# A change to a kernel

A Trainium2 kernel in raw Bass for eight cores. Each change is traced through the code before it is run; then its result is given, and at the end why.

## The inputs

From the reference program:

~~~python
D_MODEL = 2048
BATCH = 8
SEQ = 2048
DEPTH = 1
N_META = 16
POOL_WIDTH = D_MODEL // 2
POOL_WINDOWS = (2, 4, 8, 16)
N_POOL_GROUPS = len(POOL_WINDOWS)
POOL_GROUP_DIM = POOL_WIDTH // N_POOL_GROUPS
CONV_WIDTH = D_MODEL // 2
CONV_KERNEL = 31
D_FF = 4 * D_MODEL
IN_COLS = POOL_WIDTH + 2 * CONV_WIDTH + 2 * D_MODEL
RMS_EPS = 1e-6
LN_EPS = 1e-5
def setup_inputs(seed: int = 0) -> dict:
    key = jax.random.key(seed)
    ks = jax.random.split(key, 24)
    f32 = jnp.float32
    n = lambda k, shape, s: jax.random.normal(k, shape, f32) * s
    gain = lambda k, shape: 1.0 + 0.05 * jax.random.normal(k, shape, f32)
    return {
        "x": jax.random.normal(ks[0], (BATCH, SEQ, D_MODEL), f32),
        "meta": n(ks[1], (N_META, D_MODEL), 1.0),
        "g_pre_mix": gain(ks[2], (DEPTH, D_MODEL)),
        "w_in": n(ks[3], (DEPTH, D_MODEL, IN_COLS), D_MODEL ** -0.5),
        "w_pool_grp": n(ks[4], (DEPTH, N_POOL_GROUPS, POOL_GROUP_DIM, POOL_GROUP_DIM), POOL_GROUP_DIM ** -0.5),
        "pool_scale": gain(ks[5], (DEPTH, POOL_WIDTH)),
        "w_pool_out": n(ks[6], (DEPTH, POOL_WIDTH, D_MODEL), POOL_WIDTH ** -0.5),
        "w_dw": n(ks[7], (DEPTH, CONV_KERNEL, CONV_WIDTH), CONV_KERNEL ** -0.5),
        "b_dw": n(ks[8], (DEPTH, CONV_WIDTH), 0.02),
        "conv_ln_g": gain(ks[9], (DEPTH, CONV_WIDTH)),
        "conv_ln_b": n(ks[10], (DEPTH, CONV_WIDTH), 0.02),
        "w_conv_out": n(ks[11], (DEPTH, CONV_WIDTH, D_MODEL), CONV_WIDTH ** -0.5),
        "w_o": n(ks[12], (DEPTH, D_MODEL, D_MODEL), D_MODEL ** -0.5),
        "g_post_mix": gain(ks[13], (DEPTH, D_MODEL)),
        "g_pre_mlp": gain(ks[14], (DEPTH, D_MODEL)),
        "w_up": n(ks[15], (DEPTH, D_MODEL, D_FF), D_MODEL ** -0.5),
        "w_down": n(ks[16], (DEPTH, D_FF, D_MODEL), D_FF ** -0.5),
        "g_post_mlp": gain(ks[17], (DEPTH, D_MODEL)),
    }
~~~

## The kernel

This version passes the check below. Parts that the changes do not touch are left out, as marked.

~~~python
import contextlib
import itertools
import numpy as np
import concourse.bass as bass
import concourse.mybir as mybir
# ... lines 6 to 11 stand in the diff
D = 2048
SEQ = 2048
NMETA = 16
CW = 1024
KCONV = 31
TP = 1024
NPASS = SEQ // TP
RMS_EPS = 1e-6
# ... lines 20 to 23 left out
class Counts:
    def __init__(self):
        self.now = {}
        self.value = {}
        self.strict = False
    def restart(self, strict):
        self.now = {}
        self.strict = strict
    def up(self, sem, *step):
        n = self.now.get(sem, 0) + 1
        self.now[sem] = n
        assert self.value.setdefault((sem,) + step, n) == n, (sem, step)
        return 1
    def at(self, sem, *step):
        if self.strict:
            return self.value[(sem,) + step]
        return self.value.get((sem,) + step, 1)
class Dry:
    def then_inc(self, sem, n):
        return self
    def wait_ge(self, sem, n):
        return self
    def step(self, *a, **k):
# ... lines 47 to 49 left out
def build_program():
    nc = bass.Bass("TRN2", target_bir_lowering=False, dynamic_dma_scratch_size=DMA_SCRATCH)
    def din(name, shape):
        return nc.dram_tensor(name, list(shape), F32, kind="ExternalInput").ap()
# ... lines 54 to 61 left out
    w_up_d = din("w_up", [32, 128, 4096])
    w_dn_d = din("w_dn", [32, 128, 4096])
    out_d = nc.dram_tensor("out", [16, 128, SEQ], F32, kind="ExternalOutput").ap()
    h_d = nc.dram_tensor("h_keep", [16, 128, SEQ], F32, kind="Internal").ap()
# ... lines 66 to 72 stand in the diff
    ptr = [SB_BASE]
    def room(nbytes):
        at = ptr[0]
        ptr[0] += (nbytes + 31) // 32 * 32
        return at
    cst = sb(room(344 * 4), [128, 344], F32, "cst")
    wdw = cst[:, 0:248]
    gpm, gpl, gqm, gql = (cst[:, 248 + 16 * i:264 + 16 * i] for i in range(4))
    psc, bdw, lng, lnb = (cst[:, 312 + 8 * i:320 + 8 * i] for i in range(4))
    ones_f = sb(room(512), [128, 128], F32, "ones")
    eps = sb(room(12), [128, 3], F32, "eps")
    halo_z = sb(room(480), [128, 8, 15], F32, "haloz")
    halo_a = sb(room(480), [128, 8, 30], BF16, "haloa")
    wgrp = sb(room(4096), [128, 4, 2, 256], BF16, "wgrp")
    R0 = room(4 * 8192)
    U0 = room(32768)
    F0 = room(65536)
    H0 = room(32768)
    A0 = room(8 * 1056 * 2)
    P0 = room(16384)
# ... lines 93 to 100 stand in the diff
    gsb = [sb(F0 + 32768 * h + 16384, [128, 16, 512], BF16, f"gsb{h}") for h in range(2)]
    hid = sb(H0, [128, 16, TP], BF16, "hid")
    cc = sb(H0, [128, 8, TP], F32, "cc")
    pB = [[sb(H0 + 4096 * j + 2048 * h, [128, 512], BF16, f"pB{j}_{h}") for j in range(8)] for h in range(2)]
    hsq = sb(H0, [128, 8, 512], F32, "hsq")
    vst = sb(H0 + 16384, [128, 2, TP], F32, "vst")
    sgst = sb(H0 + 24576, [128, 2, TP], F32, "sgst")
    aa = sb(A0, [128, 8, 1056], BF16, "aa")
    pA = sb(P0, [128, 8, TP], BF16, "pA")
    def piece(i, name):
        return sb(S0 + 2048 * i, [128, 512], F32, name)
    acs, acq = piece(0, "acs"), piece(1, "acq")
    csq = [piece(2 + i, f"csq{i}") for i in range(2)]
    sa = [[sb(U0 + 16384 * (1 - h) + 2048 * i, [128, 512], F32, f"sa{h}{i}") for i in range(8)] for h in range(2)]
    idle = piece(4, "idle")
    tb = [piece(6 + i, f"tb{i}") for i in range(2)]
# ... lines 117 to 122 stand in the diff
    x_r = [accY, accH]
    n_r = [r_o, piece(9, "rn1")]
    i_r = [r_o, piece(7, "ri1")]
    xsq0 = [accY, accH]
    metaT = sb(S0 + 2048, [128, 16, 16], F32, "metaT")
    msq = sb(S0 + 3072, [128, 16, 16], F32, "msq")
    vm = sb(S0, [128, 8, 16], F32, "vm")
# ... lines 130 to 143 left out
    IN_AT = {"z": 0, "v": 4, "g": 8, "ga": 12, "gb": 20}
    RAW, NEXT = FRONT[:3], FRONT[3:6]
    SUMS_AT, ROOT_AT = (15, 2), (15, 3)
    SQUARES_AT = {(3, 3): (0, 1), (8, 3): (2, 3), (12, 0): (4, 5), (15, 0): (6, 7)}
# ... lines 148 to 162 stand in the diff
        for h in range(2):
            for og in range(4):
                ahead += [(("po", s, h, og), w_half_d[og]), (("co", s, h, og), w_half_d[4 + og])]
            if h == 0:
                ahead += [(("wo", s, 0, t), w_half_d[8 + t]) for t in range(8)]
# ... lines 168 to 179 stand in the diff
            after_pool[tile_no["wo", s, 1, t]] = s
    def cols(s, h):
        return slice(s * TP + h * 512, s * TP + h * 512 + 512)
    def groups(s):
        if s + 1 < NPASS:
            return [(0, 0, 512), (1, 0, 512)]
        return [(0, 0, 512), (1, 0, 256), (1, 256, 256)]
    LAST = NPASS - 1
    T = Counts()
    BK = {}
    with contextlib.ExitStack() as es:
        def semaphore(name):
            return es.enter_context(nc.semaphore("s_" + name))
        mm_done, act_done, dve_done = semaphore("mm_done"), semaphore("act_done"), semaphore("dve_done")
        tile_in = [semaphore(f"tile{i}") for i in range(8)]
# ... lines 195 to 201 left out
        h_kept = [semaphore(f"h_kept{i}") for i in range(2)]
# ... lines 203 to 206 left out
        def bank_of(*step):
            return banks[BK.get(step, 0)]
# ... lines 209 to 212 left out
        def tensor(e):
# ... lines 214 to 222 left out
            def next_bank(step, by):
                i = ring[0] % 6
                ring[0] += 1
                return take(i, step, by)
            def arrive(name):
                i = tile_no[name]
                e.wait_ge(tile_in[slot_of[i]], 16 * slot_use[i])
                return slots[slot_of[i]]
            def leave(name):
                T.value[("mm", "tile", tile_no[name])] = T.now["mm"]
            def group(step, by, w, n, c0, nk, rhs, pace=None, cols_n=512):
                bk = next_bank(step, by)
                for k in range(nk):
                    if pace is not None:
                        pace(k)
                    inst = e.matmul(bk[:, 0:cols_n], lhsT=w[:, k * n + c0:k * n + c0 + 128], rhs=rhs(k), start=(k == 0),
                                    stop=(k == nk - 1))
                inst.then_inc(mm_done, T.up("mm", *step))
            def raw_tile(kind, h, w):
                steps = [(kind, 0, oc, h) for oc in range(2)]
                bks = [next_bank(step, "act" if h == 1 and kind != "z" else "dve") for step in steps]
                for k in range(16):
# ... lines 245 to 248 left out
                    for oc in range(2):
                        inst = e.matmul(bks[oc], lhsT=w[:, k * 256 + oc * 128:k * 256 + oc * 128 + 128], rhs=raw[:, k, :],
# ... lines 251 to 253 left out
            def meta_group(kind, j, w, c0, i):
                step = ("m" + kind, j)
                bk = take(6 + i, step, "act")
# ... lines 257 to 260 left out
            def ones_sum(step, acc, by, bk=6, n=512, c0=0):
                b = take(bk, step, by)
                e.matmul(b[:, c0:c0 + n], lhsT=ones_f, rhs=acc, start=True, stop=True).then_inc(
                    mm_done, T.up("mm", *step))
# ... lines 265 to 284 left out
            for s in range(NPASS):
# ... lines 286 to 313 left out
                def group_maps():
                    if s == 0:
                        e.wait_ge(wgrp_in, 16)
                    for g in range(4):
                        e.wait_ge(dve_done, T.at("dve", "dsb", s, 2 * g + 1))
                        for h in range(2):
                            for dj in range(2):
                                bk = next_bank(("grp", s, 2 * g + dj, h), "act")
                                for kc in range(2):
                                    inst = e.matmul(bk, lhsT=wgrp[:, g, kc, dj * 128:(dj + 1) * 128],
# ... lines 324 to 349 left out
                def convolved(h, pr):
                    w = arrive(("co", s, h, pr // 2))
                    for j in (2 * pr, 2 * pr + 1):
                        pace = None
                        if j == 0:
                            pace = lambda k: e.wait_ge(act_done, T.at("act", "pB", s, h, k))
# ... lines 356 to 358 left out
                def out_tile(h, t):
                    w = arrive(("wo", s, h, t))
                    for oc in range(2):
                        pace = None
                        if t == 0 and oc == 0:
                            pace = lambda k: e.wait_ge(dve_done, T.at("dve", "m", s, h, k))
# ... lines 365 to 383 left out
                def up_tile(q, t, halves):
                    w = arrive(("up", s, q, t))
                    for oc in range(2):
                        for h in halves:
                            pace = None
                            if q == 0 and t == 0 and oc == 0:
                                pace = lambda k: e.wait_ge(act_done, T.at("act", "u2", s, h, k))
                            group(("up", s, q, 2 * t + oc, h), "act", w, 256, oc * 128, 16, lambda k: U[:, h, k, :], pace)
                            if q == 0 and t == 0 and oc == 0 and h == 0:
                                e.wait_ge(dve_done, T.at("dve", "ay", s, 1, 15))
# ... lines 394 to 437 stand in the diff
                            e.wait_ge(dve_done, T.at("dve", "af", s, g - 1, 15))
                            ones_sum(("NF", s, g - 1), (accY, accH)[h0][:, d0:d0 + n0], "act", 6, n0)
            last = len(groups(LAST)) - 1
            h, c0, n = groups(LAST)[last]
            e.wait_ge(dve_done, T.at("dve", "af", LAST, last, 15))
            ones_sum(("NF", LAST, last), (accY, accH)[h][:, c0:c0 + n], "act", 6, n)
        def scalar(e):
            def root(step, dst, n=512, bias=eps[:, 0:1]):
                e.wait_ge(mm_done, T.at("mm", *step))
                e.activation(out=dst, in_=bank_of(*step)[:, 0:n], func=AF.Sqrt, scale=1.0 / D,
                             bias=bias).then_inc(act_done, T.up("act", *step))
            def x_square(h, k):
# ... lines 450 to 456 left out
                e.activation(out=dst, in_=F[:, h, k, :], func=AF.Square).then_inc(act_done, T.up("act", "q0", h, k))
            e.wait_ge(dve_done, T.at("dve", "consts"))
            e.wait_ge(cst_in, 16)
            def raw_u(k):
                e.activation(out=raw[:, k, :], in_=F[:, 0, k, :], func=AF.Copy, scale=gpm[:, k:k + 1]).then_inc(
# ... lines 462 to 471 left out
            e.activation(out=msq, in_=metaT, func=AF.Square).then_inc(act_done, T.up("act", "msq"))
            def in_evict(kind, s, j, h):
                e.wait_ge(mm_done, T.at("mm", kind, s, j, h))
                bk = bank_of(kind, s, j, h)
                half = slice(h * 512, (h + 1) * 512)
                if kind == "v":
                    if j >= 2:
                        e.wait_ge(dve_done, T.at("dve", "glu", s, j - 2))
                    e.activation(out=vst[:, j % 2, half], in_=bk, func=AF.Copy).then_inc(
# ... lines 481 to 505 left out
            def meta_evict(kind, j):
                e.wait_ge(mm_done, T.at("mm", "m" + kind, j))
                bk = bank_of("m" + kind, j)
# ... lines 509 to 531 left out
            def ln_silu(s, h, j):
                e.wait_ge(dve_done, T.at("dve", "lnscale", s, h, j))
                e.activation(out=pB[h][j], in_=cc[:, j, h * 512:(h + 1) * 512], func=AF.Silu, scale=lng[:, j:j + 1],
                             bias=lnb[:, j:j + 1]).then_inc(act_done, T.up("act", "pB", s, h, j))
            n_hq = 0
            for s in range(NPASS):
                def first_tap(j):
                    e.wait_ge(dve_done, T.at("dve", "ahalo", s, j if j < 4 else 7))
                    e.activation(out=cc[:, j, :], in_=aa[:, j, 0:TP], func=AF.Identity,
                                 scale=wdw[:, j * KCONV:j * KCONV + 1], bias=bdw[:, j:j + 1]).then_inc(
# ... lines 542 to 590 left out
                for kind, t in FRONT[6 if s == 0 else 0:]:
# ... lines 592 to 594 left out
                    for oc in range(2):
                        for h in range(2):
                            in_evict(kind, s, 2 * t + oc, h)
                            if gate:
                                at = (n_gate, 2 * oc + h)
                                for j in SQUARES_AT.get(at, ()):
                                    conv_square(s, 0, j)
                                if at == ROOT_AT:
                                    ln_root(s, 0)
                    if s == 0 and kind in ("v", "g", "z"):
# ... lines 605 to 611 stand in the diff
                    if (kind, t) == ("z", 3):
                        first_tap(2)
                        first_tap(3)
                    if gate and n_gate in (4, 6):
# ... lines 616 to 623 left out
                def y_evict(h, oc):
                    e.wait_ge(mm_done, T.at("mm", "y", s, h, oc))
                    if oc == 0:
                        e.wait_ge(dve_done, T.at("dve", "m", s, h, 15))
                    bk = bank_of("y", s, h, oc)
                    e.activation(out=F[:, h, oc, :], in_=bk, func=AF.Copy).then_inc(act_done, T.up("act", "yc", s, h, oc))
                    e.activation(out=bk, in_=bk, func=AF.Square).then_inc(act_done, T.up("act", "yq", s, h, oc))
                def mlp_in(h, k):
# ... lines 632 to 634 left out
                    e.activation(out=U[:, h, k, :], in_=F[:, h, k, :], func=AF.Copy, scale=gpl[:, k:k + 1]).then_inc(
                        act_done, T.up("act", "u2", s, h, k))
                def h_square(h, k, n):
                    if k == 0:
                        if h == 0:
                            e.wait_ge(mm_done, T.at("mm", "NO", s, 1))
                    elif n >= 3:
                        e.wait_ge(dve_done, T.at("dve", "hqn", s, n - 3))
                    e.activation(out=(accY, accH)[h] if k == 0 else hqs[n % 3], in_=F[:, h, k, :],
                                 func=AF.Square).then_inc(act_done, T.up("act", "hq", s, h, k))
                def relu(q, jj, h, n):
                    e.wait_ge(mm_done, T.at("mm", "up", s, q, jj, h))
                    if n >= NRS:
                        e.wait_ge(dve_done, T.at("dve", "rs", s, n - NRS))
                    e.activation(out=rs[n % NRS], in_=bank_of("up", s, q, jj, h), func=AF.Relu).then_inc(
                        act_done, T.up("act", "up", s, q, jj, h))
# ... lines 651 to 681 left out
                for i in range(16):
                    relu(0, i, 1, n)
                    n += 1
                    for c in range(2):
                        h_square(i // 8, 2 * (i % 8) + c, nq)
# ... lines 687 to 710 stand in the diff
                        for i in range(32):
                            h, k = i // 16, i % 16
                            r = rowX_no(s + 1, h, k)
                            e.wait_ge(rowX_in[r % 3], 16 * (r // 3 + 1))
                            if i > 0:
                                e.wait_ge(dve_done, T.at("dve", "a1", s + 1, (i - 1) // 16, (i - 1) % 16))
                            e.activation(out=banks[7], in_=rowX[r % 3], func=AF.Square).then_inc(
                                act_done, T.up("act", "q1", s + 1, h, k))
                for g, (h, c0, w) in enumerate(groups(s)):
                    for oc in range(16):
                        part = F[:, h, oc, c0:c0 + w]
                        e.wait_ge(dve_done, T.at("dve", "dn3", s, g, oc, "sum"))
                        e.activation(out=bank_of("dn3", s, g, oc)[:, 0:w], in_=part, func=AF.Square).then_inc(
                            act_done, T.up("act", "fq", s, g, oc))
                        if s == LAST:
                            e.activation(out=part, in_=part, func=AF.Copy, scale=gql[:, oc:oc + 1]).then_inc(
# ... lines 727 to 736 stand in the diff
            def inverse(r, *step):
                e.wait_ge(act_done, T.at("act", *step))
                e.reciprocal(out=r, in_=r).then_inc(dve_done, T.up("dve", "inv", *step))
                e.wait_ge(dve_done, T.at("dve", "inv", *step))
            e.memset(ones_f, 1.0)
            e.memset(eps[:, 0:1], RMS_EPS)
            e.memset(eps[:, 1:2], LN_EPS)
            e.memset(eps[:, 2:3], 4.0 * RMS_EPS ** 1.5)
            e.memset(halo_a, 0.0).then_inc(dve_done, T.up("dve", "consts"))
            def raw_u(k):
                e.wait_ge(x1_in[k // 4], 16)
                if k == 0:
                    e.wait_ge(mm_done, T.at("mm", "v", 0, 1, 0))
                e.tensor_scalar(out=raw[:, k, :], in0=F[:, 1, k, :], scalar1=gpm[:, k:k + 1], scalar2=None,
                                op0=ALU.mult).then_inc(dve_done, T.up("dve", "ux", 1, k))
            def x_sum(h, k):
                acc = xsq0[h]
# ... lines 754 to 757 left out
            def scaled(h, k):
                e.scalar_tensor_tensor(out=U[:, h, k, :], in0=F[:, h, k, :], scalar=gpm[:, k:k + 1], in1=i_r[h],
                                       op0=ALU.mult, op1=ALU.mult).then_inc(dve_done, T.up("dve", "u", 0, h, k))
            def raw_evict(kind, h):
                half = slice(h * 512, (h + 1) * 512)
                for j in range(2):
                    e.wait_ge(mm_done, T.at("mm", kind, 0, j, h))
# ... lines 765 to 769 left out
                    e.tensor_tensor(out=out, in0=bank_of(kind, 0, j, h), in1=i_r[h], op=ALU.mult).then_inc(
                        dve_done, T.up("dve", kind, 0, j, h))
            def raw_scaled(kind):
                held = vst if kind == "v" else sgst
                for j in range(2):
                    e.wait_ge(act_done, T.at("act", kind, 0, j, 1))
                    e.tensor_tensor(out=held[:, j, 512:1024], in0=held[:, j, 512:1024], in1=i_r[1], op=ALU.mult).then_inc(
# ... lines 777 to 827 left out
            for s in range(NPASS):
# ... lines 829 to 879 left out
                        e.wait_ge(mm_done, T.at("mm", "tile", tile_no["gb", 0, 2]))
# ... lines 881 to 972 left out
                def square_hid(q, jj, h, n):
                    e.wait_ge(act_done, T.at("act", "up", s, q, jj, h))
                    e.tensor_tensor(out=hid[:, jj, h * 512:(h + 1) * 512], in0=rs[n % NRS], in1=rs[n % NRS],
                                    op=ALU.mult).then_inc(dve_done, T.up("dve", "hid", s, q, jj, h))
                    T.value[("dve", "rs", s, n)] = T.now.get("dve", 1)
# ... lines 978 to 1009 left out
                ahead = 12
# ... lines 1011 to 1071 left out
                for i in range(16):
                    square_hid(0, i, 1, n)
                    n += 1
                    for c in range(2):
                        h, k = i // 8, 2 * (i % 8) + c
# ... lines 1077 to 1096 stand in the diff
                                    acc = x_r[hh]
                                    e.wait_ge(act_done, T.at("act", "q1", s + 1, hh, k))
                                    if k == 0:
                                        e.tensor_copy(out=acc, in_=banks[7]).then_inc(
                                            dve_done, T.up("dve", "a1", s + 1, hh, 0))
                                    else:
                                        add(acc, banks[7], acc, "a1", s + 1, hh, k)
                def f_sum(g, oc):
                    h, c0, w = groups(s)[g]
                    acc = (accY, accH)[h][:, c0:c0 + w]
# ... lines 1107 to 1113 stand in the diff
                    r = rowV_no("U", s + 1, h, k)
                    e.wait_ge(rowV_in[r % 6], 16 * (r // 6 + 1))
                    e.scalar_tensor_tensor(out=U[:, h, k, :], in0=rowV[r % 6], scalar=gpm[:, k:k + 1],
                                           in1=n_r[h], op0=ALU.mult, op1=ALU.mult).then_inc(
                        dve_done, T.up("dve", "u", s + 1, h, k))
                for g, (h, c0, w) in enumerate(groups(s)):
                    for oc in range(17):
                        if oc < 16:
                            part = F[:, h, oc, c0:c0 + w]
                            e.wait_ge(mm_done, T.at("mm", "dn3", s, g, oc))
# ... lines 1124 to 1129 left out
                        if g > 0 and oc == 2:
                            h0, d0, w0 = groups(s)[g - 1]
# ... lines 1132 to 1139 left out
            last = len(groups(LAST)) - 1
            h, c0, w = groups(LAST)[last]
# ... lines 1142 to 1144 left out
        def gpsimd(e):
            for i, src in enumerate(tiles):
# ... lines 1147 to 1150 left out
                if i == tile_no["po", 0, 0, 0]:
                    e.wait_ge(halved, 16 * len(HALVED))
                if slot_before[i] is not None:
                    e.wait_ge(mm_done, T.at("mm", "tile", slot_before[i]))
                if i in after_conv:
                    for j in (4, 5, 6, 7):
# ... lines 1157 to 1163 stand in the diff
            e.dma_start(out=cst, in_=cst_d).then_inc(cst_in, 16)
            for g in range(8):
                e.dma_start(out=F[:, 0, 2 * g:2 * g + 2, :],
                            in_=x_d[2 * g:2 * g + 2].rearrange("k p t -> p k t")[:, :, cols(0, 0)]).then_inc(x0_in[g], 16)
            e.dma_start(out=metaT.rearrange("p k t -> p (k t)"), in_=meta_d).then_inc(meta_in, 16)
            e.wait_ge(tile_in[6], 16)
# ... lines 1170 to 1172 left out
            def keep_out(s, h, g):
                e.wait_ge(dve_done, T.at("dve", "fin", s, h, 4 * g + 3))
                e.dma_start(out=out_d[4 * g:4 * g + 4].rearrange("k p t -> p k t")[:, :, cols(s, h)],
                            in_=F[:, h, 4 * g:4 * g + 4, :]).then_inc(out_kept[h], 16)
# ... lines 1177 to 1181 left out
            def row_v(kind, s, h, k):
# ... lines 1183 to 1189 left out
                src = x_d if kind == "U" else h_d
                e.dma_start(out=rowV[n % 6], in_=src[k][:, cols(s, h)]).then_inc(rowV_in[n % 6], 16)
            for s in range(NPASS):
                e.wait_ge(mm_done, T.at("mm", "yb", s, 0, 15))
# ... lines 1194 to 1197 left out
                e.wait_ge(mm_done, T.at("mm", "yb", s, 1, 15))
# ... lines 1199 to 1204 left out
                e.dma_start(out=h_d.rearrange("k p t -> p k t")[:, :, cols(s, 0)], in_=F[:, 0, :, :]).then_inc(
                    h_kept[0], 16)
                e.wait_ge(dve_done, T.at("dve", "h", s, 1, 15))
# ... lines 1208 to 1218 stand in the diff
                    for h in range(2):
                        for k in range(16):
                            row_v("H", s, h, k)
# ... lines 1222 to 1228 stand in the diff
                    rowU_in[i], 16)
            for i in range(4):
                last_rows(0, i)
            for g, (h, c0, w) in enumerate(groups(LAST)):
                for i in range(4):
                    e.wait_ge(dve_done, T.at("dve", "fin", LAST, g, i))
                    at = LAST * TP + h * 512 + c0
                    e.dma_start(out=out_d[4 * i:4 * i + 4].rearrange("k p t -> p k t")[:, :, at:at + w],
                                in_=F[:, h, 4 * i:4 * i + 4, c0:c0 + w]).then_inc(out_kept[h], 16)
                    if h == 0:
                        last_rows(1, i)
            e.wait_ge(out_kept[0], 64 * NPASS)
            e.wait_ge(out_kept[1], 64 * NPASS + 64)
# ... lines 1242 to 1259 left out
        return np.asarray(v, dtype=np.float32).reshape(n, 128).T
# ... lines 1261 to 1265 left out
        np.asarray(w_dw, dtype=np.float32)[0].T.reshape(8, 128, KCONV).transpose(1, 0, 2).reshape(128, 8 * KCONV),
        chan(np.asarray(g_pre_mix)[0], 16), chan(np.asarray(g_pre_mlp)[0], 16), chan(np.asarray(g_post_mix)[0], 16),
        chan(np.asarray(g_post_mlp)[0], 16), chan(np.asarray(pool_scale)[0], 8), chan(np.asarray(b_dw)[0], 8),
        chan(np.asarray(conv_ln_g)[0], 8), chan(np.asarray(conv_ln_b)[0], 8)], axis=1)
# ... lines 1270 to 1290 left out
~~~

## The check

Each version is built for the chip and then run in the instruction-level simulator with its race detector on. The run must end, and the outputs must be finite and agree with the reference within bounds. A version can fail by a data race, a semaphore race, a deadlock, NaN or inf, wrong values, a read of memory that it has not written, or a refusal by the build. The simulator fills memory that was never written with NaN and refuses most reads of bytes that still belong to an earlier tile.

## Change 1, to the kernel above

~~~diff
--- before.py
+++ after.py
@@ -6,6 +6,7 @@
 from concourse.bass_utils import run_bass_kernel_spmd
 F32 = mybir.dt.float32
 BF16 = mybir.dt.bfloat16
+F16 = mybir.dt.float16
 AF = mybir.ActivationFunctionType
 ALU = mybir.AluOpType
 AX = mybir.AxisListType
@@ -66,7 +67,7 @@
     w_half_d = nc.dram_tensor("w_half", [16, 128, 4096], BF16, kind="Internal").ap()
     cnt = [0]
     def sb(off, shape, dt, name):
-        nbytes = int(np.prod(shape[1:])) * (2 if dt == BF16 else 4)
+        nbytes = int(np.prod(shape[1:])) * (4 if dt == F32 else 2)
         cnt[0] += 1
         assert off + nbytes <= SB_END, (name, off, nbytes)
         return nc.alloc_sbuf_tensor_at(f"{name}_{cnt[0]}", list(shape), dt, offset=off).ap()
@@ -93,8 +94,12 @@
     S0 = room(22528)
     SLOT_AT = [R0 + 8192 * i for i in range(4)] + [A0, A0 + 8192, P0, P0 + 8192]
     slots = [sb(SLOT_AT[i], [128, 4096], BF16, f"slot{i}") for i in range(8)]
+    slots_up = [sb(SLOT_AT[i], [128, 16, 256], F16, f"slotup{i}") for i in range(4)]
     U = sb(U0, [128, 2, 16, 512], BF16, "u")
     raw = sb(A0, [128, 16, 512], BF16, "raw")
+    un = sb(U0, [128, 2, 16, 512], F16, "un")
+    sm1, sm2, sm4 = (sb(A0 + 8192 * i, [128, 8, 512], F16, f"sm{i}") for i in range(3))
+    wsum = [sb(at, [128, 3, 8, 128], F16, "wsum") for at in (A0 + 24576, S0 + 4096)]
     F = sb(F0, [128, 2, 16, 512], F32, "f")
     zx = [sb(F0 + 4160 * i, [128, 1040], F32, f"zx{i}") for i in range(4)]
     gsa = [sb(F0 + 32768 * h, [128, 16, 512], BF16, f"gsa{h}") for h in range(2)]
@@ -117,6 +122,9 @@
     pt = [sb(S0 + 8192 + 4160 * i, [128, 1040], F32, f"pt{i}") for i in range(2)]
     accY, accH, r_o = piece(8, "accY"), piece(9, "accH"), piece(10, "ro")
     e4 = [piece(i, f"e4{i}") for i in range(2)]
+    r_h = [piece(i, f"rh{i}") for i in range(2)]
+    snap = [piece(i, f"snap{i}") for i in (5, 6, 7)] + [sb(A0 + 30720, [128, 512], F32, "snapx")] + [
+        piece(i, f"snap{i}") for i in (0, 1)]
     hqs = [piece(2 + i, f"hqs{i}") for i in range(3)]
     NRS = 3
     rs = [piece(5 + i, f"rs{i}") for i in range(NRS)]
@@ -148,15 +156,17 @@
     AHEAD = 3
     tiles, tile_no, slot_of, slot_use, slot_before = [], {}, [], [], []
     users = [[] for _ in range(8)]
+    tile_to = []
     def add_tile(name, src, slot):
         i = len(tiles)
+        tile_to.append(slots_up[slot].rearrange("p k c -> p (k c)") if name[0] == "up" and name[2] > 0 else slots[slot])
         tile_no[name] = i
         tiles.append(src)
         slot_of.append(slot)
         slot_before.append(users[slot][-1] if users[slot] else None)
         users[slot].append(i)
         slot_use.append(len(users[slot]))
-    after_conv, after_pool = {}, {}
+    after_conv, after_pool, after_sums = {}, {}, {}
     HALVED = [w_po_d[i] for i in range(4)] + [w_co_d[i] for i in range(4)] + [w_o_d[i] for i in range(8)]
     for s in range(NPASS):
         ahead = [((kind, s, t), w_in_d[IN_AT[kind] + t]) for kind, t in FRONT]
@@ -168,12 +178,16 @@
         ring = itertools.cycle(range(4))
         for i, (name, src) in enumerate(ahead):
             add_tile(name, src, i + 2 if s == 0 and i in (4, 5) else next(ring))
-        back = [(("wo", s, 1, t), w_half_d[8 + t]) for t in range(8)]
+        for t in range(8):
+            add_tile(("wo", s, 1, t), w_half_d[8 + t], t)
         for q in range(4):
-            back += [(("up", s, q, t), w_up_d[q * 8 + t]) for t in range(8)]
-            back += [(("dn", s, q, t), w_dn_d[q * 8 + t]) for t in range(8)]
-        for i, (name, src) in enumerate(back):
-            add_tile(name, src, i % 8)
+            for t in range(8):
+                add_tile(("up", s, q, t), w_up_d[q * 8 + t], t if q == 0 else t % 4)
+            for t in range(8):
+                add_tile(("dn", s, q, t), w_dn_d[q * 8 + t], t if q == 3 else t % 4)
+            if q == 3:
+                for t in range(4, 8):
+                    after_sums[tile_no["dn", s, 3, t]] = s
         for t in (4, 5):
             after_conv[tile_no["wo", s, 1, t]] = s
         for t in (6, 7):
@@ -394,44 +408,81 @@
                                 ones_sum(("NO", s, 1), accY, "act")
                     if 1 in halves:
                         leave(("up", s, q, t))
-                def dn_tile(q, t, halves):
+                def dn_first(q, steps, w):
+                    at = [next_bank(step, "dve") for step, oc, h in steps]
+                    for k0, k1 in ((0, 14), (14, 16)):
+                        for bk, (step, oc, h) in zip(at, steps):
+                            for k in range(k0, k1):
+                                e.wait_ge(act_done, T.at("act", "hid", s, q, k, h))
+                                inst = e.matmul(bk, lhsT=w[:, k * 256 + oc * 128:k * 256 + oc * 128 + 128],
+                                                rhs=hid[:, k, h * 512:(h + 1) * 512], start=(k == 0), stop=(k == 15))
+                            if k1 == 16:
+                                inst.then_inc(mm_done, T.up("mm", *step))
+                def dn_tile(q, t):
                     w = arrive(("dn", s, q, t))
-                    for oc in range(2):
-                        for h in halves:
-                            pace = None
+                    if t == 0 and q > 0:
+                        dn_first(q, [(("dn", s, q, oc, h), oc, h) for oc in range(2) for h in range(2)], w)
+                    else:
+                        for oc in range(2):
+                            for h in range(2):
+                                pace = None
+                                if t == 0 and oc == 0:
+                                    pace = lambda k: e.wait_ge(dve_done, T.at("dve", "hid", s, q, k, h))
+                                group(("dn", s, q, 2 * t + oc, h), "dve", w, 256, oc * 128, 16,
+                                      lambda k: hid[:, k, h * 512:(h + 1) * 512], pace)
                             if t == 0 and oc == 0:
-                                pace = lambda k: e.wait_ge(dve_done, T.at("dve", "hid", s, q, k, h))
-                            group(("dn", s, q, 2 * t + oc, h), "act" if q == 0 else "dve", w, 256, oc * 128, 16,
-                                  lambda k: hid[:, k, h * 512:(h + 1) * 512], pace)
+                                e.wait_ge(dve_done, T.at("dve", "ah", s, 1, 15))
+                                ones_sum(("NH", s, 0), accY, "act")
+                                ones_sum(("NH", s, 1), accH, "act", 7)
                     leave(("dn", s, q, t))
+                def product(step, by, rhs, w):
+                    bk = next_bank(step, by)
+                    for k in range(8):
+                        inst = e.matmul(bk, lhsT=w(k), rhs=rhs(k), start=(k == 0), stop=(k == 7))
+                    inst.then_inc(mm_done, T.up("mm", *step))
+                def seven(q):
+                    for t in range(8):
+                        arrive(("up", s, q, t))
+                        w, ws = slots_up[t % 4], wsum[t % 2]
+                        if q == 1 and t == 0:
+                            e.wait_ge(dve_done, T.at("dve", "un", s, 1, 15))
+                        product(("p1", s, q, t), "act", lambda k: un[:, 0, k, :], lambda k: w[:, k, 0:128])
+                        product(("p2", s, q, t), "dve", lambda k: un[:, 0, 8 + k, :], lambda k: w[:, 8 + k, 0:128])
+                        e.wait_ge(dve_done, T.at("dve", "wsum1", s, q, t))
+                        product(("p6", s, q, t), "dve", lambda k: sm2[:, k, :], lambda k: ws[:, 1, k, :])
+                        e.wait_ge(dve_done, T.at("dve", "wsum2", s, q, t))
+                        product(("p7", s, q, t), "dve", lambda k: un[:, 1, k, :], lambda k: w[:, k, 128:256])
+                        product(("p5", s, q, t), "dve", lambda k: sm1[:, k, :], lambda k: ws[:, 0, k, :])
+                        product(("p3", s, q, t), "dve", lambda k: sm4[:, k, :], lambda k: w[:, 8 + k, 128:256])
+                        e.wait_ge(dve_done, T.at("dve", "wsum3", s, q, t))
+                        product(("p4", s, q, t), "dve", lambda k: un[:, 1, 8 + k, :], lambda k: ws[:, 2, k, :])
+                        leave(("up", s, q, t))
+                        if q == 2 and t == 0 and s + 1 < NPASS:
+                            e.wait_ge(dve_done, T.at("dve", "a1", s + 1, 1, 15))
+                            ones_sum(("N1", s + 1, 0), accY, "act")
+                            ones_sum(("N1", s + 1, 1), accH, "act", 7)
                 for q in range(4):
                     if q == 0:
                         for h in range(2):
                             for t in range(8):
                                 up_tile(0, t, (h,))
                     else:
-                        for t in range(8):
-                            up_tile(q, t, (0, 1))
-                            if q == 1 and t == 0:
-                                e.wait_ge(dve_done, T.at("dve", "ah", s, 1, 15))
-                                ones_sum(("NH", s, 0), accY, "act")
-                                ones_sum(("NH", s, 1), accH, "act", 7)
-                            if q == 2 and t == 0 and s + 1 < NPASS:
-                                e.wait_ge(dve_done, T.at("dve", "a1", s + 1, 1, 15))
-                                ones_sum(("N1", s + 1, 0), accY, "act")
-                                ones_sum(("N1", s + 1, 1), accH, "act")
+                        seven(q)
                     if q < 3:
                         for t in range(8):
-                            dn_tile(q, t, (0, 1))
+                            dn_tile(q, t)
                 for g, (h, c0, n) in enumerate(groups(s)):
                     for t in range(8):
                         w = arrive(("dn", s, 3, t))
-                        for oc in range(2):
-                            pace = None
-                            if t == 0 and oc == 0 and c0 == 0:
-                                pace = lambda k: e.wait_ge(dve_done, T.at("dve", "hid", s, 3, k, h))
-                            group(("dn3", s, g, 2 * t + oc), "dve", w, 256, oc * 128, 16,
-                                  lambda k: hid[:, k, h * 512 + c0:h * 512 + c0 + n], pace, n)
+                        if t == 0 and g == 0:
+                            dn_first(3, [(("dn3", s, g, oc), oc, 0) for oc in range(2)], w)
+                        else:
+                            for oc in range(2):
+                                pace = None
+                                if t == 0 and oc == 0 and c0 == 0:
+                                    pace = lambda k: e.wait_ge(act_done, T.at("act", "hid", s, 3, k, h))
+                                group(("dn3", s, g, 2 * t + oc), "dve", w, 256, oc * 128, 16,
+                                      lambda k: hid[:, k, h * 512 + c0:h * 512 + c0 + n], pace, n)
                         leave(("dn", s, 3, t))
                         if t == 0 and g > 0:
                             h0, d0, n0 = groups(s)[g - 1]
@@ -605,7 +656,7 @@
                         for oc in range(2):
                             meta_evict(kind, 2 * t + oc)
                     if s > 0 and (kind, t) == ("v", 0):
-                        root(("NF", s - 1, 1), e4[1], bias=0.0)
+                        root(("NF", s - 1, 1), e4[1])
                     if s > 0 and (kind, t) == ("z", 1):
                         first_tap(0)
                         first_tap(1)
@@ -687,24 +738,30 @@
                         if 2 * (i % 8) + c > 0:
                             nq += 1
                 for h in range(2):
-                    e.wait_ge(h_kept[h], 16 * (s + 1))
-                for oc in range(16):
-                    for h in range(2):
-                        e.wait_ge(mm_done, T.at("mm", "dn", s, 0, oc, h))
-                        e.activation(out=F[:, h, oc, :], in_=bank_of("dn", s, 0, oc, h), func=AF.Copy).then_inc(
-                            act_done, T.up("act", "dn", s, 0, oc, h))
+                    root(("NH", s, h), r_h[h])
+                e.wait_ge(dve_done, T.at("dve", "dn", s, 0, 15, 1))
+                def relu_square(q, t, oc, h, n):
+                    j = 2 * t + oc
+                    e.wait_ge(dve_done, T.at("dve", "up", s, q, j, h))
+                    e.activation(out=snap[n % 6], in_=snap[n % 6], func=AF.Relu).then_inc(
+                        act_done, T.up("act", "relu", s, q, j, h))
+                    e.wait_ge(act_done, T.at("act", "relu", s, q, j, h))
+                    e.activation(out=hid[:, j, h * 512:(h + 1) * 512], in_=snap[n % 6], func=AF.Square).then_inc(
+                        act_done, T.up("act", "hid", s, q, j, h))
+                    T.value[("act", "snap", s, n)] = T.now["act"]
                 for q in range(1, 4):
-                    for jj in range(16):
-                        for h in range(2):
-                            relu(q, jj, h, n)
-                            n += 1
-                        if q == 1 and jj == 1:
-                            for h in range(2):
-                                e.wait_ge(mm_done, T.at("mm", "NH", s, h))
-                                e.activation(out=e4[h], in_=bank_of("NH", s, h), func=AF.Square,
-                                             scale=4.0 * RMS_EPS ** 0.5 / D, bias=eps[:, 2:3]).then_inc(
-                                    act_done, T.up("act", "NH", s, h))
-                        if q == 2 and jj == 1 and s + 1 < NPASS:
+                    for t in range(8):
+                        n = ((q - 1) * 8 + t) * 4
+                        e.wait_ge(mm_done, T.at("mm", "p1", s, q, t))
+                        if n >= 6:
+                            e.wait_ge(act_done, T.at("act", "snap", s, n - 6))
+                        e.activation(out=snap[n % 6], in_=bank_of("p1", s, q, t), func=AF.Copy).then_inc(
+                            act_done, T.up("act", "p1", s, q, t))
+                        relu_square(q, t, 0, 0, n + 1)
+                        relu_square(q, t, 1, 1, n + 3)
+                        relu_square(q, t, 1, 0, n)
+                        relu_square(q, t, 0, 1, n + 2)
+                        if q == 2 and t == 1 and s + 1 < NPASS:
                             root(("N1", s + 1, 0), n_r[0])
                             root(("N1", s + 1, 1), n_r[1])
                     if q == 1 and s + 1 < NPASS:
@@ -727,10 +784,10 @@
                                 act_done, T.up("act", "fg", s, g, oc))
                         if g > 0 and oc == 1:
                             h0, d0, w0 = groups(s)[g - 1]
-                            root(("NF", s, g - 1), e4[h0][:, d0:d0 + w0], w0, bias=0.0)
+                            root(("NF", s, g - 1), e4[h0][:, d0:d0 + w0], w0)
             last = len(groups(LAST)) - 1
             h, c0, w = groups(LAST)[last]
-            root(("NF", LAST, last), e4[h][:, c0:c0 + w], w, bias=0.0)
+            root(("NF", LAST, last), e4[h][:, c0:c0 + w], w)
         def vector(e):
             def add(out, a, b, *step):
                 return e.tensor_tensor(out=out, in0=a, in1=b, op=ALU.add).then_inc(dve_done, T.up("dve", *step))
@@ -1077,20 +1134,109 @@
                         if k > 0:
                             h_sum(h, k, nq)
                             nq += 1
+                for h in range(2):
+                    inverse(r_h[h], "NH", s, h)
+                r_2 = [accY, accH]
+                for h in range(2):
+                    e.tensor_tensor(out=r_2[h], in0=r_h[h], in1=r_h[h], op=ALU.mult).then_inc(
+                        dve_done, T.up("dve", "r2", s, h))
+                def unit(h, k):
+                    if h == 0 and k == 0:
+                        e.wait_ge(mm_done, T.at("mm", "up", s, 0, 15, 1))
+                    e.scalar_tensor_tensor(out=un[:, h, k, :], in0=F[:, h, k, :], scalar=gpl[:, k:k + 1], in1=r_h[h],
+                                           op0=ALU.mult, op1=ALU.mult).then_inc(dve_done, T.up("dve", "un", s, h, k))
+                def tok_sums(k):
+                    e.wait_ge(dve_done, T.at("dve", "un", s, 1, 8 + k))
+                    e.tensor_tensor(out=sm1[:, k, :], in0=un[:, 1, k, :], in1=un[:, 1, 8 + k, :], op=ALU.add).then_inc(
+                        dve_done, T.up("dve", "sm1", s, k))
+                    e.wait_ge(dve_done, T.at("dve", "sm1", s, k))
+                    e.tensor_tensor(out=sm2[:, k, :], in0=sm1[:, k, :], in1=un[:, 0, k, :], op=ALU.subtract).then_inc(
+                        dve_done, T.up("dve", "sm2", s, k))
+                    e.tensor_tensor(out=un[:, 1, k, :], in0=un[:, 0, k, :], in1=un[:, 1, k, :], op=ALU.subtract).then_inc(
+                        dve_done, T.up("dve", "sm3", s, k))
+                    e.wait_ge(dve_done, T.at("dve", "sm2", s, k))
+                    e.tensor_tensor(out=sm4[:, k, :], in0=un[:, 0, 8 + k, :], in1=sm2[:, k, :], op=ALU.subtract).then_inc(
+                        dve_done, T.up("dve", "sm4", s, k))
+                def w_sum(q, t, i):
+                    w, to = slots_up[t % 4], wsum[t % 2]
+                    b11, b12, b21, b22 = w[:, 0:8, 0:128], w[:, 0:8, 128:256], w[:, 8:16, 0:128], w[:, 8:16, 128:256]
+                    if i == 0:
+                        n = tile_no["up", s, q, t]
+                        e.wait_ge(tile_in[slot_of[n]], 16 * slot_use[n])
+                        if t >= 2:
+                            e.wait_ge(mm_done, T.at("mm", "p4", s, q, t - 2))
+                        elif q > 1:
+                            e.wait_ge(mm_done, T.at("mm", "p4", s, q - 1, t + 6))
+                    elif i != 2:
+                        e.wait_ge(dve_done, T.at("dve", f"wsum{i // 2}", s, q, t))
+                    out, a, b = ((to[:, 0], b12, b11), (to[:, 1], b22, to[:, 0]), (b12, b22, b12), (to[:, 2], b21, to[:, 1]))[i]
+                    e.tensor_tensor(out=out, in0=a, in1=b, op=ALU.subtract).then_inc(
+                        dve_done, T.up("dve", f"wsum{i}", s, q, t))
+                def plus(to, a, read, q, t, *step):
+                    e.wait_ge(mm_done, T.at("mm", read, s, q, t))
+                    add(to, bank_of(read, s, q, t), a, *step)
+                def combine(q, t, ahead):
+                    n = ((q - 1) * 8 + t) * 4
+                    low, c11, high, c22 = (snap[(n + i) % 6] for i in range(4))
+                    e.wait_ge(act_done, T.at("act", "p1", s, q, t))
+                    plus(c11, low, "p2", q, t, "up", s, q, 2 * t, 0)
+                    T.value[("dve", "p2", s, q, t)] = T.now.get("dve", 1)
+                    if ahead:
+                        w_sum(q, t + 1, 0)
+                    e.wait_ge(dve_done, T.at("dve", "up", s, q, 2 * t, 0))
+                    plus(low, low, "p6", q, t, "p6", s, q, t)
+                    if ahead:
+                        w_sum(q, t + 1, 1)
+                    e.wait_ge(dve_done, T.at("dve", "p6", s, q, t))
+                    if n >= 4:
+                        e.wait_ge(act_done, T.at("act", "snap", s, n - 4))
+                    plus(high, low, "p7", q, t, "p7", s, q, t)
+                    if ahead:
+                        w_sum(q, t + 1, 2)
+                    e.wait_ge(dve_done, T.at("dve", "p7", s, q, t))
+                    plus(low, low, "p5", q, t, "low", s, q, t)
+                    if n >= 4:
+                        e.wait_ge(act_done, T.at("act", "snap", s, n - 3))
+                    plus(c22, high, "p5", q, t, "up", s, q, 2 * t + 1, 1)
+                    T.value[("dve", "p5", s, q, t)] = T.now.get("dve", 1)
+                    if ahead:
+                        w_sum(q, t + 1, 3)
+                    e.wait_ge(dve_done, T.at("dve", "low", s, q, t))
+                    plus(low, low, "p3", q, t, "up", s, q, 2 * t + 1, 0)
+                    T.value[("dve", "p3", s, q, t)] = T.now.get("dve", 1)
+                    e.wait_ge(dve_done, T.at("dve", "up", s, q, 2 * t + 1, 1))
+                    plus(high, high, "p4", q, t, "up", s, q, 2 * t, 1)
+                    T.value[("dve", "p4", s, q, t)] = T.now.get("dve", 1)
+                for oc in range(16):
+                    for k in (2 * oc, 2 * oc + 1):
+                        if k < 16:
+                            unit(0, k)
+                            unit(1, k)
+                    for h in range(2):
+                        if oc == 0:
+                            e.wait_ge(h_kept[h], 16 * (s + 1))
+                            e.wait_ge(dve_done, T.at("dve", "r2", s, h))
+                        e.wait_ge(mm_done, T.at("mm", "dn", s, 0, oc, h))
+                        e.wait_ge(dve_done, T.at("dve", "un", s, h, oc))
+                        e.tensor_tensor(out=F[:, h, oc, :], in0=bank_of("dn", s, 0, oc, h), in1=r_2[h],
+                                        op=ALU.mult).then_inc(dve_done, T.up("dve", "dn", s, 0, oc, h))
+                    if oc >= 8:
+                        tok_sums(oc - 8)
                 for q in range(1, 4):
-                    for jj in range(16):
-                        for h in range(2):
-                            square_hid(q, jj, h, n)
-                            n += 1
-                        if q == 2 and jj == 2 and s + 1 < NPASS:
+                    for i in range(4):
+                        w_sum(q, 0, i)
+                    for t in range(8):
+                        if q == 1 and t == 0:
+                            e.wait_ge(dve_done, T.at("dve", "sm4", s, 7))
+                        combine(q, t, t < 7)
+                        if q == 2 and t == 1 and s + 1 < NPASS:
                             inverse(n_r[0], "N1", s + 1, 0)
                             inverse(n_r[1], "N1", s + 1, 1)
                     if q < 3:
                         for oc in range(16):
                             for h in range(2):
                                 e.wait_ge(mm_done, T.at("mm", "dn", s, q, oc, h))
-                                if q > 0:
-                                    add(F[:, h, oc, :], bank_of("dn", s, q, oc, h), F[:, h, oc, :], "dn", s, q, oc, h)
+                                add(F[:, h, oc, :], bank_of("dn", s, q, oc, h), F[:, h, oc, :], "dn", s, q, oc, h)
                                 if q == 1 and s + 1 < NPASS:
                                     i = oc * 2 + h
                                     hh, k = i // 16, i % 16
@@ -1107,7 +1253,11 @@
                     e.wait_ge(act_done, T.at("act", "fq", s, g, oc))
                     if oc > 0:
                         e.wait_ge(dve_done, T.at("dve", "af", s, g, oc - 1))
-                    add(acc, bank_of("dn3", s, g, oc)[:, 0:w], e4[h][:, c0:c0 + w] if oc == 0 else acc, "af", s, g, oc)
+                    if oc == 0:
+                        e.tensor_copy(out=acc, in_=bank_of("dn3", s, g, oc)[:, 0:w]).then_inc(
+                            dve_done, T.up("dve", "af", s, g, oc))
+                    else:
+                        add(acc, bank_of("dn3", s, g, oc)[:, 0:w], acc, "af", s, g, oc)
                     T.value[("dve", "dn3", s, g, oc)] = T.now.get("dve", 1)
                 def next_u(i):
                     h, k = i // 16, i % 16
@@ -1157,7 +1307,9 @@
                         e.wait_ge(dve_done, T.at("dve", "tap", after_conv[i], j, 1, KCONV - 1))
                 if i in after_pool:
                     e.wait_ge(mm_done, T.at("mm", "ya", after_pool[i], 1, 15))
-                e.dma_start(out=slots[slot_of[i]], in_=src).then_inc(tile_in[slot_of[i]], 16)
+                if i in after_sums:
+                    e.wait_ge(act_done, T.at("act", "hid", after_sums[i], 3, 14, 1))
+                e.dma_start(out=tile_to[i], in_=src).then_inc(tile_in[slot_of[i]], 16)
                 if 8 <= i < 8 + len(HALVED):
                     e.dma_start(out=w_half_d[i - 8], in_=HALVED[i - 8]).then_inc(halved, 16)
         def sync(e):
@@ -1208,11 +1360,11 @@
                 e.dma_start(out=h_d.rearrange("k p t -> p k t")[:, :, cols(s, 1)], in_=F[:, 1, :, :]).then_inc(
                     h_kept[1], 16)
                 if s < LAST:
-                    e.wait_ge(dve_done, T.at("dve", "ah", s, 1, 15))
+                    e.wait_ge(mm_done, T.at("mm", "p4", s, 1, 7))
                     for h in range(2):
                         for k in range(16):
                             row_x(s + 1, h, k)
-                    e.wait_ge(dve_done, T.at("dve", "hid", s, 3, 15, 1))
+                    e.wait_ge(act_done, T.at("act", "hid", s, 3, 14, 1))
                     for h in range(2):
                         for k in range(16):
                             row_v("U", s + 1, h, k)
@@ -1222,7 +1374,7 @@
                             if k % 4 == 3 and k > 3:
                                 keep_out(s, h, k // 4 - 1)
                         keep_out(s, h, 3)
-            e.wait_ge(mm_done, T.at("mm", "up", LAST, 3, 15, 1))
+            e.wait_ge(mm_done, T.at("mm", "p4", LAST, 3, 7))
             def last_rows(h, i):
                 e.dma_start(out=rowU[:, 4 * i:4 * i + 4, :],
                             in_=h_d[4 * i:4 * i + 4].rearrange("k p t -> p k t")[:, :, cols(LAST, h)]).then_inc(
~~~

### Trace

1. Hunks in order.
 - `F16` added; `sb` counts 2 bytes for it.
 - New views: `slots_up`, `un` (over `U`), `sm1/sm2/sm4`, two `wsum`, `r_h`, six `snap`.
 - Tile schedule: `up` q>0 and `dn` q<3 use slots 0-3; `after_sums` gates the four last `dn` q=3 tiles.
 - PE: `dn_first`, `seven` with seven products per tile, `NH` moved into q=0's `dn`, `N1` sums on banks 6 and 7.
 - Scalar: `NF` roots take the default bias; `root("NH")` to `r_h`; the q=0 `dn` eviction goes; `relu_square` added.
 - Vector: `r_2`, `unit`, `tok_sums`, `w_sum`, `combine`; `f_sum` starts with a copy.
 - Gpsimd writes `tile_to`; sync's waits change.

2. Space. `P0` = `A0`+16896 and `S0` = `A0`+33280. `sm1/2/4` cover `A0`+0..24576, `wsum[0]` 24576..30720 (3*8*128*2 = 6144) and `snapx` 30720..32768, so all lie inside the old slots 4-7. `wsum[1]` is `S0`+4096..10240, pieces 2, 3, 4, which are `hqs`. `r_h` is pieces 0, 1 and so equals `snap[4]`, `snap[5]`. No growth.

3. Algebra, with A from `un` and B from the tile. `sm1` = A21+A22, `sm2` = sm1-A11, `un[:,1,0:8]` becomes A11-A21, `sm4` = A12-sm2. `w_sum` gives T1 = B12-B11, T2 = B22-T1, b12 := B22-B12, and `to[:,2]` = B21-T2, the negated T4. Then c11 = p1+p2; low = p1+p6; high = low+p7; low += p5; c22 = high+p5; low += p3 gives C12; high + p4 gives C21, because p4 carries the negated sign. `low` is published as `"up", 2t+1, 0` and `high` as `"up", 2t, 1`; `relu_square` uses n for (1,0), n+1 for (0,0), n+2 for (0,1), n+3 for (1,1). These are the Winograd identities, with halves in the right places.

4. Scale. For q=0, `hid` comes from unnormalised `U`; `in1=r_2[h]` multiplies by r squared, as relu squared requires. For q>0, `unit` already includes r. The sum in `F` is then at true scale, so the ordinary `eps[:,0:1]` bias in `NF` fits and the added `e4` term is rightly gone.

5. Does `un` overwrite `U` too soon? `unit(0,0)` waits for `"up", s, 0, 15, 1`, the last q=0 product (h=1, t=7, oc=1). The TensorE page says matmuls complete in program order, so all `U` and slot 4-7 reads are over; this covers `sm`, `wsum[0]` and `snapx` too. `F` is overwritten only after `h_kept` and `"un", s, h, oc`. At oc=0 units 0 and 1 are issued; at oc=7, 14 and 15. `tok_sums(0)` runs at oc=8. Closed.

6. `r_h`: scalar writes it after `NH`, and `inverse` waits on it and on itself. `r_2` overwrites `accY/accH` after both `NH` sums were read, since `inverse` waits for roots that wait for them. `snap[4]` is first written at n=4, after p1 of q=1, t=1. PE waited for `"un", s, 1, 15` before t=0, so `r_h` has been read.

7. Snap ring, by hand. t=0: 0,1,2,3. t=1, n=4: low 4, c11 5, high 0, c22 1; high waits `snap n-4` = 0 and c22 waits 1. t=2, n=8: low 2 waits snap 2; c11 is slot 3, last used as n=3. No separate wait names 3, but vector waits for `"act","p1"` of t=2, behind every scalar step of t=0 and 1 on a strict FIFO. Last, n=92: low 2, c11 3, high 4, c22 5; high waits 88 and c22 waits 89. Closed.
 In `combine`, every in-place add waits for the read before it: `p6` behind `up 2t,0`, `low` behind `p7`, the final `high` behind c22.

8. Weights. `wsum[t % 2]` is reused after p4 of t-2, or of (q-1, t+6). Step i=1 waits wsum0, so i=2 overwrites b12 after its first reader finished; i=3 waits wsum1. PE waits wsum1 before p6, wsum2 before p7 and wsum3 before p4. p1 and p2 read columns 0:128 while vector may write 128:256; the bytes are disjoint. The next DMA to the slot waits for `leave`, set after p4, which itself waited for wsum3. That also orders the second `tile_in` waiter before the next increment.

9. Banks. Seven products on six banks put p4(t) on p1(t)'s bank. Can this deadlock? Scalar copies p1(t) after finishing t-1, which needs only p4(t-1), already issued. `combine(t-1)` also runs `w_sum(t)`, needing tile t and p4(t-2). Tile t's slot waits for tile t-4 or an earlier `dn`. No cycle. Keys for p2, p5, p3 and p4 are set directly; p6, p7 and p1 have their own counts. The wait lines inside `take` are left out.

10. `NH`: PE runs two groups of `dn` q=0, then waits for `"ah", s, 1, 15`, earlier on vector. Scalar roots follow, vector inverts, then evicts. PE fills its banks and stalls until then, but `NH` is already issued. `dn_first` holds four banks (two for q=3) and waits for `hid`; those need only products issued before it. The groups use separate banks, so `start` clears nothing of another.

11. `hid` reuse: q=1 writes follow `"dn", s, 0, 15, 1`; q=2 and q=3 writes depend on vector results issued after evicting all of the previous `dn`. Scalar's last `hid` per quarter is (14, 1), which is what sync and `after_sums` name. Tile dn(3,4) therefore lands after `sm`, `wsum[0]` and `snapx` have been used; tiles 0-3 keep PE going.

12. Rows. The address of `rowX` is left out. If it shares pieces 2-4 with `hqs`, the DMA waits for p4 (1,7), the last q=1 reader of `wsum[1]`, and vector's next write, w_sum(2,1), follows every `a1`, which waited for each square. That order holds. The left-out `rowV` address is covered likewise by `hid` (3,14,1). `last_rows` waits for p4 (3,7), the final read of `un`. `N1` on bank 7 follows `a1` (1,15), so the squares there were consumed.

13. Legality. `w_up` F32 to F16 casts on the gpsimd queue, which the DMA page allows. Vector adds take one PSUM input each. `wsum` operands are all [128, 8, 128] fp16. Matmul pairs are fp16 with fp16 and give 512 fp32 columns, one bank. Values near 1 times 0.02 fit fp16 well.

14. No fault stands. The riskiest access is the in-place `b12` write beside running products, closed by `e.wait_ge(dve_done, T.at("dve", "wsum2", s, q, t))` and the `leave` after p4. The remaining doubt is in left-out lines that could name a removed count such as `("dve","hid",s,3,...)`. The forecast is that the version passes.

Verdict before the run: it passes the check (chance of passing: 82 in 100).

### Result

The version passed the check.

## Why change 1 passed

A near version failed with a data race:

~~~text
RaceCondition: Single-core race (core 0)
WRITE(slotup0_15_57) without proper synchronization with prior op READ(slotup0_15_57) which is DVE instruction #901, but this WRITE is only synchronized with DVE instructions through #900. The current op is SDMA packets on SWDGE queue 0 (qPoolDynamic) engines 0,1,2,3,4,5,6,7,8,9,10,11,12,13,14,15 (#97 on engine 0).
Prior Instruction I-21406 : DVE TensorTensor out=[dt.float16@wsum_25_67_set+2048:[[3072, 128], [1, 1024]]] in=[dt.float16@slotup0_15_57_set+2048:[[4096, 128], [256, 8], [1, 128]], dt.float16@wsum_25_67_set+1024:[[3072, 128], [1, 1024]]] op=AluOpType.subtract  update:S[s_dve_done]++1
[cut]
~~~

From that version to this one:

~~~diff
--- before.py
+++ after.py
@@ -455,11 +455,11 @@
                         product(("p5", s, q, t), "dve", lambda k: sm1[:, k, :], lambda k: ws[:, 0, k, :])
                         product(("p3", s, q, t), "dve", lambda k: sm4[:, k, :], lambda k: w[:, 8 + k, 128:256])
-                        leave(("up", s, q, t))
                         e.wait_ge(dve_done, T.at("dve", "wsum3", s, q, t))
                         product(("p4", s, q, t), "dve", lambda k: un[:, 1, 8 + k, :], lambda k: ws[:, 2, k, :])
+                        leave(("up", s, q, t))
                         if q == 2 and t == 0 and s + 1 < NPASS:
                             e.wait_ge(dve_done, T.at("dve", "a1", s + 1, 1, 15))
                             ones_sum(("N1", s + 1, 0), accY, "act")
-                            ones_sum(("N1", s + 1, 1), accH, "act")
+                            ones_sum(("N1", s + 1, 1), accH, "act", 7)
                 for q in range(4):
                     if q == 0:
~~~

The place that could most easily have broken is the reuse of a weight slot. From q = 1 on, VectorE as well as TensorE reads the `up` tile: `w_sum` step 3 computes `to[:, 2]` from `b21` (`w[:, 8:16, 0:128]`) minus `to[:, 1]`. The gpsimd refill waits only for `T.at("mm", "tile", slot_before[i])`, the TensorE count that `leave` records. That count covers VectorE's last read only if TensorE has waited for it before the recorded matmul. Here TensorE waits for `"wsum3"`, issues p4, and then calls `leave`, so the refill follows p4, which follows the read.

In the near version `leave` stood before that wait and recorded p3's count. Of the `wsum` counts, the waits printed in `seven` before p3 name only `wsum1` and `wsum2`. For t > 0 the left-out bank wait in `take` may order more, because p3 reuses the bank of the previous p4. For t = 0, whose tile lies in slot 0, that bank last held a `dn` group that was evicted before `wsum3` ran. The message names exactly the uncovered read: a DVE subtract from `slotup0` at element offset 2048, eight rows of 128, with `wsum` at +1024 as second input and +2048 as output. That is `wsum3`. The SWDGE write was synchronised with DVE through #900, and the read was #901. Moving `leave` below p4 covers it. The deciding rule, that a slot's release must cover every engine that reads it, comes from the code and the message.

On a chip. No chip run of this version is shown, and a pass in the simulator leaves that open.

The trace in hindsight. The forecast was right. Step 8 decided it: it places `leave` after p4, which itself waited for wsum3, and so closes the very pair the near version's message reports. One statement is false. Step 2 says that `sm1/2/4`, `wsum[0]` and `snapx` all lie inside the old slots 4-7, but slot 5 ends at `A0`+16384 and slot 6 begins at `P0` = `A0`+16896. `sm4` (16384..24576) therefore also covers the 512 bytes between them, which are the tail of `aa`. So the argument about slot readers in step 5 does not by itself cover those bytes. They also need the last reads of `aa` to be over, and the pass shows no fault there. The other recounted figures hold: `S0` = `A0`+33280, 6144 bytes per `wsum`, and the snap slots at n = 4, 8 and 92. Step 9 rested on the left-out waits inside `take`, and step 12 on the left-out `rowX` and `rowV` addresses. The pass settles those doubts for the simulator only, and step 14's doubt about removed count names already for the build, where the strict `at` looks each name up. Step 12's bank 7 remark gave only the order after `a1` (1,15). Whether bank 6 for the second `N1` sum would fail was not run separately.

To carry over. When a change makes a second engine read a buffer whose refill waits on one engine's count, check that the recorded count comes after an instruction that already waited for the second engine's last read.
